# A change to a kernel

A Trainium2 kernel in raw Bass. Each change is traced through the code before it is run; then its result is given, and at the end why.

## The inputs

From the reference program:

~~~python
D_MODEL = 1024
BATCH = 1
SEQ = 256
DEPTH = 1
N_META = 16
D_MIX = 2 * D_MODEL
EPS = 1e-6
HG_WIDTH = D_MIX // 2
HG_DK = 128
HG_HEADS = HG_WIDTH // 128
HG_DV = HG_WIDTH // HG_HEADS
HG_KEY = HG_HEADS * HG_DK
HG_CHUNK = 16
M2_WIDTH = D_MIX - HG_WIDTH
M2_HEADDIM = 64
M2_HEADS = M2_WIDTH // M2_HEADDIM
M2_STATE = 128
M2_GROUPS = 2
M2_HPG = M2_HEADS // M2_GROUPS
M2_GN = M2_GROUPS * M2_STATE
M2_XBC = M2_WIDTH + 2 * M2_GN
M2_CONV = 4
M2_CHUNK = 64
DT_MIN = 1e-3
DT_MAX = 1e-1
D_FF = 2816
FFN_CONV = 3
PROJ_SIZES = (HG_KEY, HG_KEY, HG_WIDTH, HG_WIDTH, M2_WIDTH, M2_XBC, M2_HEADS)
D_PROJ = sum(PROJ_SIZES)
PROJ_SPLITS = tuple(int(v) for v in np.cumsum(PROJ_SIZES)[:-1])
GRID_W = 64
CTX_LEN = 256
CONV_WIDTH = D_MODEL // 2
RET_HEADS = 4
RET_HEAD_DIM = (D_MODEL - CONV_WIDTH) // RET_HEADS
RET_WIDTH = RET_HEADS * RET_HEAD_DIM
MIX_WIDTH = CONV_WIDTH + RET_WIDTH
RET_CHUNK = 128
ROPE_BASE = 10000.0
N_EXPERTS = 16
EC_CAPACITY_FACTOR = 2
RMS_EPS = 1e-6
def setup_inputs(seed=0):
    out = dict(first_inputs(seed))
    for name, value in second_inputs(seed + 1).items():
        if name != "x":
            out[name + "_2"] = value
    return out
def setup_inputs(seed=0):
    import zlib
    import numpy as np
    out = dict(_drawn_inputs(seed))
    spreads = {}
    factors = {'hg_lb_logits': 4.429,
     'post_ffn_g_2': 4.024,
     'conv_b_2': 3.062,
     'ret_norm_g_2': 3.85,
     'b_router_2': 4.817}
    for name, (base, spread) in spreads.items():
        noise = np.random.default_rng([zlib.crc32(name.encode()), seed]).standard_normal(out[name].shape)
        drawn = base * np.exp(spread * noise) if base else spread * noise
        out[name] = jnp.asarray(drawn.astype(out[name].dtype))
    for name, factor in factors.items():
        out[name] = (out[name] * factor).astype(out[name].dtype)
    return out
~~~

## The kernel

This version passes the check below. Parts that the changes do not touch are left out, as marked.

~~~python
from contextlib import ExitStack
import numpy as np
import concourse.bass as bass
from concourse import mybir
F32 = mybir.dt.float32
F32R = mybir.dt.float32r
U32 = mybir.dt.uint32
ACT = mybir.ActivationFunctionType
ALU = mybir.AluOpType
AX = mybir.AxisListType.X
P = 128
D = 1024
# ... lines 13 to 54 left out
for _name, _n in [("ident", P), ("rot", P), ("causal", P), ("mask", 4 * P), ("reset", 4 * T), ("sel8", 8),
# ... lines 56 to 60 left out
def constants():
# ... lines 62 to 66 left out
    put("ident", np.eye(P))
# ... lines 68 to 91 left out
        self.engine, self.sem, self.n, self.turn = engine, sem, 0, 0
# ... lines 93 to 107 left out
def build(nc, a, out):
    with ExitStack() as ctx:
# ... lines 110 to 112 left out
        def ev(name):
            if name not in sems:
                sems[name] = ctx.enter_context(nc.semaphore("s_" + name))
            return sems[name]
# ... lines 117 to 141 left out
        ps = ctx.enter_context(nc.psum_tensor("ps", [P, 8, 512], F32))
# ... lines 143 to 160 left out
        ident = cs("ident")
# ... lines 162 to 342 left out
            chunks.append((u, view))
        def kcols(u, m, n=KT):
            return slot(u)[:, 0:n * 512].rearrange("p (k c) -> p k c", c=512)[:, :, m * P:m * P + P]
        for j in SPLIT:
            chunk(f"i{j}", u_in[j // 4], kcols(u_in[j // 4], j % 4))
        for i in range(2 * FT):
            u = u_up[i // 4]
            chunk(f"f{i}", u, slot(u).rearrange("p (k s c) -> p k s c", k=KT, s=2)[:, :, i % 2, (i // 2 % 2) * P:(i // 2 % 2) * P + P])
        for k, i in DOWN:
            u = u_dn[k // 4][i]
            chunk(f"d{k}.{i}", u, kcols(u, k % 4, DK[i][1] - DK[i][0]))
        for r in range(28):
            chunk(f"q{r}", u_in2[r // 4], kcols(u_in2[r // 4], r % 4))
        def rounded(c):
            nk = chunks[c][1].shape[1]
            at = (c % HB) * KT * P
            return ring[:, RING - 1, at:at + nk * P].rearrange("p (k c) -> p k c", k=nk)
        seq = [f"x{k}" for k in range(5, KT)] + [f"y{k}" for k in range(KT)]
        for j in range(NPROJ):
            seq += ["dt"] * (j == 12) + [f"p{j}"]
        seq += ["mz0"]
        seq += [f"o{k}" for k in range(KT) if k != 3] + ["n2"]
        seq += [f"f{i}" for i in range(2 * FT)] + [f"d{k}" for k in range(KT)] + ["n4", "n3"]
        seq += [f"q{j}" for j in range(28)]
        TN = {name: i for i, name in enumerate(seq)}
        def bank_of(name):
            return ps[:, TN[name] % TB, :]
        block = ctx.enter_context(nc.Block())
        PAR_LOADS = [10, 6, 5, 1]
        @block.sync
        def _(sp):
            def load(dst, src, sem, **kw):
                sp.dma_start(dst, src, **kw).then_inc(ev(sem), 16)
            load(cst[:, 0:P], a["cst"][:, 0:P], "ident_loaded")
            load(tok[0:16, 0, :], a["meta_tokens"], "tok_loaded")
            load(tok[16:128, 0, :], a["x"][0, 0:112], "tok_loaded")
            load(tok[:, 1, :], a["x"][0, 112:240], "tok_loaded")
            load(tok[0:16, 2, :], a["x"][0, 240:256], "tok_loaded")
            def stream(u):
                if u >= RING1:
                    sp.wait_ge(ev("units_used"), u - RING1 + 1)
                for dst, src in units[u]:
                    sp.dma_start(dst, src).then_inc(slot_ready(u), 16)
            def rows(name, src):
                b, r, n = PAR[name]
                n = src.shape[0]
                load(prow[r:r + n, b, :], src, "par2_loaded" if b else "par_loaded")
            def r1(w):
                return w.rearrange("o (k p) -> (o k) p", p=P)
            def more_parameters():
                rows("fin", a["final_norm_w"].rearrange("(k p) -> k p", p=P))
                rows("ffw01", r1(a["ffn_conv_w"][0, 0:2]))
                rows("prem", r1(a["pre_mix_g_2"]))
                rows("postm", r1(a["post_mix_g_2"]))
                rows("pref", r1(a["pre_ffn_g_2"]))
                rows("postf", r1(a["post_ffn_g_2"]))
                rows("ffw2", r1(a["ffn_conv_w"][0, 2:3]))
                rows("ffb", r1(a["ffn_conv_b"]))
                rows("cw2", r1(a["conv_w_2"][0]))
                rows("cb2", r1(a["conv_b_2"]))
                rows("retn", r1(a["ret_norm_g_2"]))
                rows("bada", r1(a["b_ada_2"]))
                load(chan[:, 0, 0:1], a["m2_dt_bias"].rearrange("o h -> h o"), "small_loaded")
                load(chan[:, 0, 1:2], a["m2_a_log"].rearrange("o h -> h o"), "small_loaded")
                for half in range(2):
                    load(bcast8[64 * half:64 * half + 64, 0:8],
                         a["m2_d"].rearrange("o (k two) -> o two k", two=2)[:, half, :].to_broadcast([64, 8]), "small_loaded",
                         allow_slow_non_contiguous=True)
                load(bcast8[:, 8:24], a["b_router_2"].to_broadcast([P, 16]), "small_loaded")
                load(bcast8[:, 24:32], a["ret_decay_logit_2"].rearrange("o d h -> o (d h)").to_broadcast([P, 8]), "small_loaded")
                load(wsm[:, 0], kview(w_in)[:, :, 6656:6672], "small_loaded")
                load(wsm[:, 1], kview(a["w_router_2"][0]), "small_loaded")
            for u in range(U0):
                stream(u)
                if u == 0:
                    rows("lb0", r1(a["hg_lb_logits"][0:1]))
                    rows("lb1", r1(a["hg_lb_logits"][1:2]))
                    rows("hgn", r1(a["hg_norm_w"]))
                    rows("m2cw", r1(a["m2_conv_w"][0]))
                    rows("m2cb", r1(a["m2_conv_b"]))
# ... lines 423 to 429 stand in the diff
                    load(ctok[:], a["ctx_2"][0].rearrange("(w p) c -> p w c", p=P), "ctx_loaded")
                if u == u_dn[1][1]:
                    sp.wait_ge(ev("units_used"), u_up[-1] + 1)
                    load(dist[:].rearrange("p a b -> p (a b)"), a["dist"], "dist_loaded")
            def expert_unit(used, e, i, after=0, first=False):
                dst = None if first and i == FIRST - 1 else place(i, first)
                if i < 8:
                    w = a["w_gate_2" if i < 4 else "w_up_2"][0, after:][e]
                    src = w.rearrange("(b p k) c -> b p k c", p=P, k=2)[i % 4]
                    if dst is None:
                        sp.wait_ge(ev("units_used"), used)
                        for k in range(2):
                            sp.dma_start(parted[k], src[:, k, :]).then_inc(ev(f"extra{EXTRA - 1}_loaded"), 16)
                        return
                    dst = dst.rearrange("p (k c) -> p k c", k=2)
                else:
                    w = a["w_down_2"][0, after:].rearrange("e f c -> (e f) c")[bass.ds(e * DE, DE), :]
                    src = w.rearrange("(b p j) c -> b p j c", p=P, j=4)[i - 8]
                    dst = dst.rearrange("p (j c) -> p j c", j=4)
                sp.wait_ge(ev("units_used"), used)
                if first and len(EARLY) <= i < FIRST:
                    sp.dma_start(dst, src).then_inc(ev(f"extra{i - len(EARLY)}_loaded"), 16)
                else:
                    sp.dma_start(dst, src).then_inc(ev(f"slot{unit_slot(i, first)}_loaded"), 16)
            last_of = [[u for u in range(U0) if u % RING1 == s] for s in range(RING1)]
            for i in range(12):
                if i == len(EARLY):
                    sp.wait_ge(ev("conv_gated"), 1)
                if i < len(EARLY) - 1 or FIRST <= i < FIRST + 2:
                    expert_unit(last_of[unit_slot(i, True)][-1] + 1, 0, i, first=True)
                elif i < FIRST:
                    expert_unit(u_in2[-1] + 1, 0, i, first=True)
                else:
                    expert_unit(U0 + i - RING - EXTRA + 1, 0, i, first=True)
            for n in range(12, 12 + len(EARLY) + EXTRA + RING - 12):
                expert_unit(U0 + n - RING - EXTRA + 1, 1, n - 12)
            BEGUN = len(EARLY) + EXTRA + RING - 12
            with sp.Fori(0, NE - 2) as e:
                for i in range(BEGUN, 12 + BEGUN):
                    expert_unit(e * 12 + (12 + U0 + i - RING + 1), e, i % 12, 1 + i // 12)
            for i in range(BEGUN, 12):
                expert_unit((NE - 1) * 12 + (U0 + i - RING + 1), NE - 1, i)
            for w in range(2):
                for half in range(2):
                    s = slice(512 * half, 512 * half + 512)
                    sp.wait_ge(ev("out_ready"), 2 * w + half + 1)
                    sp.dma_start(out[0, w * P:w * P + P, s], xtok[:, w, s]).then_inc(ev("stored"), 16)
            sp.wait_ge(ev("stored"), 64)
        @block.tensor
        def _(pe):
            opened = [0]
            def open_tile(name):
                assert TN[name] == opened[0], (name, opened[0])
                if opened[0] >= TB:
                    pe.wait_ge(ev("tiles_freed"), opened[0] - TB + 1)
                opened[0] += 1
                return bank_of(name)
            def done(mm):
                mm.then_inc(ev("tiles_done"), 1)
            def weights(u):
                pe.wait_ge(slot_ready(u), ready_at[u])
            def used(u_count=1):
                pe.wait_ge(ev("tiles_done"), opened[0])
                pe.nop().then_inc(ev("units_used"), u_count)
            def group(pairs, o):
                for i, (l, r) in enumerate(pairs):
                    mm = pe.matmul(o, l, r, start=i == 0, stop=i == len(pairs) - 1)
                return mm
            def split_products(name, o, xhi, xlo, k0=0, first=True, last=True, x_ready=None, ks=None, ready="u_tiles"):
                c = CH[name]
                if c < len(SPLIT):
                    pe.wait_ge(ev("in_lo"), 1 + c + KT * (c > 0))
                else:
                    pe.wait_ge(ev("w_lo"), c - len(SPLIT) + 1)
                hi, lo = r_(rounded(c)), r_(chunks[c][1])
                nk = hi.shape[1]
                for k in ks or range(nk):
                    if x_ready is not None:
                        pe.wait_ge(ev(ready), x_ready + k + 1)
                    pe.matmul(o, hi[:, k, :], r_(xhi(k0 + k)), start=first and k == 0, stop=False)
                    mm = pe.matmul(o, hi[:, k, :], r_(xlo(k0 + k)), start=False, stop=False)
                    if k == nk - 1:
                        mm.then_inc(ev("hi_used"), 1)
                    mm = pe.matmul(o, lo[:, k, :], r_(xhi(k0 + k)), start=False, stop=last and k == nk - 1)
                return mm
            squares = [0]
            def norm_sum(name, n, src, w=ones, nk=KT):
                o = open_tile(name)
                for k in range(nk):
                    squares[0] += 1
# ... lines 520 to 527 stand in the diff
            def turn_parameters(blocks):
                for b in blocks:
                    n = PAR_ROWS[b]
                    mm = pe.transpose(ps[:, 3 if b == 0 else 4, b * P:b * P + n], prow[0:n, b, :], ident[0:n, 0:n])
                mm.then_inc(ev("par_turned"), 1)
# ... lines 533 to 545 stand in the diff
            def ada(n):
                third, part = divmod(n, 4)
                weights(u_ada[n])
                if n == 0:
                    pe.wait_ge(ev("cond_ready"), 1)
                elif part == 0:
                    pe.wait_ge(ev("mod_done"), third)
                w = slot(u_ada[n]).rearrange("p (k c) -> p k c", k=2)
                for k in range(2):
                    for j in range(4):
                        mm = pe.matmul(ps[32 * j:32 * j + 32, 3, :], cond[:, 2 * part + k, :], w[:, k, 512 * j:512 * j + 512],
                                       start=part == 0 and k == 0, stop=part == 3 and k == 1)
                if n in (9, 11):
                    mm.then_inc(ev("mod_sums"), 1)
                else:
                    mm.then_inc(ev("units_used"), 1)
            def turn_mod(third):
                pe.wait_ge(ev("mod_row"), third + 1)
                src = mrow2 if third == 2 else mrow
                for b in range(4):
                    mm = pe.matmul(ps[:, 3, 8 * b:8 * b + 8], src[:, b * P:b * P + P], cs("sel8"), start=True, stop=True)
                mm.then_inc(ev("mod_turned"), 1)
            def m2_turn_rows():
                pe.wait_ge(ev("m2_rows"), 1)
                for i, row in enumerate((1, 0, 3)):
                    for w, (t0, n) in enumerate(WINDOWS):
                        mm = pe.transpose(ps[0:n, 4, (w * 3 + i) * 16:(w * 3 + i) * 16 + 16], ch(row)[:, t0:t0 + n], ident[0:16, 0:16])
                mm.then_inc(ev("m2_rows_turned"), 1)
            def m2_turn(g):
                pe.wait_ge(ev("m2_conv"), 12)
                pe.wait_ge(ev("m2_tk"), 1)
                if g:
                    pe.wait_ge(ev("m2_out"), 4)
                for w, (t0, n) in enumerate(WINDOWS):
                    for c in range(4):
                        pe.transpose(ps[0:n, 4 + w, c * P:c * P + P], proj[:, TX + 4 * g + c, t0:t0 + n], ident)
                for w in range(2):
                    mm = pe.transpose(ps[:, 7, w * P:w * P + P], proj[:, TBM + g, w * P:w * P + P], ident)
                mm.then_inc(ev("m2_turned"), 1)
            def m2_states(g):
                pe.wait_ge(ev("m2_staged"), g + 1)
                for w in range(2):
                    s = slice(w * P, w * P + P)
                    pe.matmul(ps[:, 4, w * P:w * P + P], proj[:, TBM + g, s], proj[:, TCM + g, s], start=True, stop=True)
                pe.matmul(ps[0:16, 5, 0:16], proj[:, TBM + g, 256:T], proj[:, TCM + g, 256:T], start=True, stop=True)
                for w in range(2):
                    mm = pe.matmul(ps[:, 6 + w, :], m2_b[:, w, :], m2_xe[:, w, :], start=True, stop=True)
                mm.then_inc(ev("m2_update"), 1)
            def m2_spread(q):
                pe.wait_ge(ev("m2_group"), q // 2 + 1)
                pe.wait_ge(ev("m2_tk"), 1)
                if q % 2:
                    pe.wait_ge(ev("m2_out"), 2 * q)
                for w, (t0, n) in enumerate(WINDOWS):
                    for j in range(4):
                        hd = 4 * q + j
                        mm = pe.matmul(ps[:, (4, 5, 7)[w], j * n:j * n + n], r_(m2_pick[:, hd:hd + 1]).to_broadcast([48, P]),
                                       r_(m2_halves[:, t0:t0 + n]), start=True, stop=True)
                mm.then_inc(ev("m2_a"), 1)
            def m2_heads(q):
                pe.wait_ge(ev("m2_pc"), q + 1)
                if q:
                    pe.wait_ge(ev("m2_out"), 2 * q)
                for pair in range(2):
                    def each(product):
                        for hh in range(2):
                            j = 2 * pair + hh
                            mm = product(ps[64 * hh:64 * hh + 64, 6 + pair, :], j, slice((4 * (q % 2) + j) * M2P, (4 * (q % 2) + j + 1) * M2P))
                        return mm
                    each(lambda o, j, c: pe.matmul(o[:, 0:128], m2_x[:, 0, c], m2P0[:, j, :], start=True, stop=True))
                    each(lambda o, j, c: pe.matmul(o[:, 128:256], m2_x[:, 1, c], m2P1[:, j, :], start=True, stop=False))
                    each(lambda o, j, c: pe.matmul(o[:, 128:256], m2_S[:, 0, c], m2C[:, j, 0:128], start=False, stop=True))
                    each(lambda o, j, c: pe.matmul(o[:, 256:T], m2_x[0:16, 2, c], m2P2[:, j, :], start=True, stop=False))
                    mm = each(lambda o, j, c: pe.matmul(o[:, 256:T], m2_S[:, 1, c], m2C[:, j, 128:144], start=False, stop=True))
                    mm.then_inc(ev("m2_y"), 1)
            def hg_turn(h):
                b = h % 2
                pe.wait_ge(ev("hg_staged"), h + 1)
                if h:
                    pe.wait_ge(ev("hg_gated"), h)
                else:
                    pe.wait_ge(ev("m2_out"), 8)
                for w, (t0, n) in enumerate(WINDOWS):
                    pe.transpose(ps[0:n, 6, w * P:w * P + P], proj[:, TI + h, t0:t0 + n], ident)
                for w in range(2):
                    mm = pe.transpose(ps[:, 7, w * P:w * P + P], hg_D[:, b, 3, w * P:w * P + P], ident)
                mm.then_inc(ev("hg_turned"), 1)
                keys = [hg_K0[:, b], hg_D[:, b, 0, :], hg_D[:, b, 1, :], hg_D[:, b, 2, :]]
                for l in range(4):
                    q = hg_B[:, b, max(l - 1, 0), :]
                    for w in range(2):
                        s = slice(w * P, w * P + P)
                        pe.matmul(ps[:, 4 + l // 2, (l % 2) * 256 + w * P:(l % 2) * 256 + w * P + P], keys[l][:, s], q[:, s], start=True, stop=True)
                pe.wait_ge(ev("hg_v"), h + 1)
                pe.matmul(ps[0:16, 6, 384:400], hg_K0[:, b, 256:T], hg_B[:, b, 0, 256:T], start=True, stop=True).then_inc(ev("hg_scores"), 1)
                pe.wait_ge(ev("hg_ke"), h + 1)
                for w in range(2):
                    mm = pe.matmul(ps[:, 7, w * P:w * P + P], hg_ke[:, w, :], hg_v[:, w, :], start=True, stop=True)
                mm.then_inc(ev("hg_update"), 1)
            def hg_out(h):
                b = h % 2
                pe.wait_ge(ev("hg_masked"), h + 1)
                pe.matmul(ps[:, 6, 0:128], hg_v[:, 0, :], hg_P[:, 0, :], start=True, stop=True)
                group([(hg_v[:, 1, :], hg_P[:, 1, :]), (hg_S[:, 0, :], hg_B[:, b, 3, 128:256])], ps[:, 6, 128:256])
                pe.matmul(ps[:, 6, 256:T], hg_v[0:16, 2, :], hg_P2[0:16, :], start=True, stop=False)
                pe.matmul(ps[:, 6, 256:T], hg_S[:, 1, :], hg_B[:, b, 3, 256:T], start=False, stop=True).then_inc(ev("hg_out"), 1)
            def hg_mean(h):
                pe.wait_ge(ev("hg_squared"), h + 1)
                if h == 0:
                    pe.wait_ge(ev("mod_done"), 2)
                elif h < HEADS - 1:
                    pe.wait_ge(ev("hg_log_mean"), h)
                pe.matmul(ps[:, 7 if h == HEADS - 1 else 3, 0:T], ones1[:], hg_sq, start=True, stop=True).then_inc(ev("hg_mean"), 1)
            def hgrn(j):
                h = (j - 32) // 3
                if j >= 32 and h < HEADS:
                    (hg_turn, hg_out, hg_mean)[(j - 32) % 3](h)
            for j in range(NPROJ):
                n, m = divmod(j, 4)
                if j == 12:
# ... lines 666 to 672 stand in the diff
                    m2_turn_rows()
                if j in (17, 24):
                    m2_turn((17, 24).index(j))
                if j in (18, 25):
                    m2_states((18, 25).index(j))
                if j in (21, 23, 28, 30):
                    m2_heads((21, 23, 28, 30).index(j))
                if j in (19, 21, 26, 28):
                    m2_spread((19, 21, 26, 28).index(j))
                hgrn(j)
                if j == 18:
                    turn_mod(0)
                if j == 22:
                    ada(4)
                o = open_tile(f"p{j}")
                if m == 0:
                    weights(u_in[n])
                if j in SPLIT:
                    mm = split_products(f"i{j}", o[:, 0:T], lambda k: uin(0, k), lambda k: uin(1, k),
                                        x_ready=1 if j == SPLIT[0] else None, ready="in_lo")
                w = kcols(u_in[n], m)
                for k in range(KT):
                    if j in SPLIT:
                        continue
                    if j == 32 and k == 6:
                        turn_mod(1)
                    if j == 0:
                        pe.wait_ge(ev("u_full"), k + 1)
                    mm = pe.matmul(o[:, 0:T], w[:, k, :], uT[:, k, :], start=k == 0, stop=k == KT - 1)
                done(mm)
                if j == 0:
                    pe.wait_ge(ev("par_loaded"), 16 * (PAR_LOADS[0] - 1))
                    pe.wait_ge(ev("start_steps"), 3)
                    pe.wait_ge(ev("stream_tiles"), KT)
                    turn_parameters([0])
                    pe.wait_ge(ev("cst_loaded"), 16)
                if m == 3:
                    used()
                    if n < 8 and n != 4:
                        ada(n)
            def out_products(k, o, blocks, first=False, last=False):
                cb, m = divmod(k, 4)
                for n, b in enumerate(blocks):
                    half, i = divmod(b, KT)
                    if half:
                        pe.wait_ge(ev("m2_normed"), 1 + i // 4)
                    else:
                        pe.wait_ge(ev("hg_head"), i + 1)
                    weights(u_out[cb][half])
                    x = proj[:, (TZ if half else TQ) + i, KEPT0:T]
                    mm = pe.matmul(o[:, 0:KEPT], kcols(u_out[cb][half], m)[:, i, :], x,
                                   start=first and n == 0, stop=last and n == len(blocks) - 1)
                return mm
            def out_used():
                pe.nop().then_inc(ev("units_used"), 2)
            early = []
            def three(blocks, first=False, last=False):
                for k in range(3):
                    if first:
                        early.append(open_tile(f"o{k}"))
                    mm = out_products(k, early[k], blocks, first, last)
                return mm
            hgrn(52)
            norm_sum("mz0", T, lambda k: proj[:, TX + k, :], ones4, 4)
            three(range(0, 4), first=True)
            hgrn(53)
            three(range(4, 6))
            hgrn(54)
            pe.wait_ge(ev("hg_log_mean"), HEADS - 1)
            for k in range(4):
                squares[0] += 1
                pe.wait_ge(ev("squares"), squares[0])
                mm = pe.matmul(ps[:, 3, 0:T], ones4[:], proj[:, TX + 4 + k, :], start=k == 0, stop=k == 3)
            mm.then_inc(ev("mz1_done"), 1)
            three(range(8, 12))
            three(range(12, 14))
            hgrn(55)
            three(range(14, 16))
            out_products(3, ps[:, 3, :], [0, 1, 2, 3, 4, 5] + list(range(8, 16)), first=True)
            three([6])
# ... lines 753 to 791 left out
            for i in range(FT):
# ... lines 793 to 798 left out
                if 13 <= i <= 16:
# ... lines 800 to 804 left out
                    for kk in range(2):
                        for w_ in range(2):
                            mm = pe.transpose(ps[:, 4 + c % 2, kk * L + w_ * P:kk * L + w_ * P + P],
                                              ctok[:, w_, (2 * c + kk) * P:(2 * c + kk) * P + P], ident)
# ... lines 809 to 832 left out
            def spread_rows(gain, bank):
                for k in range(KT):
                    mm = pe.matmul(ps[:, bank + k // 4, (k % 4) * P:(k % 4) * P + P], gain[:, k:k + 1].to_broadcast([P, P]), ident,
# ... lines 836 to 860 left out
            def turn_v(h):
# ... lines 862 to 864 left out
                for t in range(4):
                    mm = pe.transpose(ps[:, 6 + h % 2, t * P:t * P + P], pv[:, h, t * P:t * P + P], ident)
# ... lines 867 to 887 left out
            def stream_to_tokens(w):
# ... lines 889 to 893 left out
                for k in range(KT):
                    mm = pe.transpose(ps[:, 4 + k // 4, (k % 4) * P:(k % 4) * P + P], xT(k)[:, w * P:w * P + P], ident)
# ... lines 896 to 926 left out
            def stream_to_channels(w):
                for half in range(2):
# ... lines 929 to 931 left out
                    for m in range(4):
                        k = 4 * half + m
                        mm = pe.transpose(ps[:, half, m * P:m * P + P], xtok[:, w, k * P:k * P + P], ident)
# ... lines 935 to 955 left out
            for w in range(2):
                pe.wait_ge(ev("router_steps"), 2 + w + 1)
                mm = pe.transpose(ps[0:16, 3, 128 + w * P:128 + w * P + P], aff[:, w, :], ident)
            mm.then_inc(ev("router_products"), 1)
            pick = ident.rearrange("p (a k) -> p k a", k=2)
# ... lines 961 to 968 left out
            for w in range(2):
                mm = pe.transpose(ps[:, 3, w * 16:w * 16 + 16], rtk[0:16, 3, w * P:w * P + P], ident[0:16, 0:16])
# ... lines 971 to 982 left out
            def expert(e, first=False, last=False):
# ... lines 984 to 986 left out
                for w in range(2):
                    mm = pe.transpose(ps[:, 3, 256 + w * P:256 + w * P + P], sg4[:, w].rearrange("p j s -> p (j s)"), ident)
# ... lines 989 to 1003 left out
                for b in range(4):
                    mm = pe.transpose(ps[:, 2, b * P:b * P + P], he.rearrange("p (c j) -> p j c", j=4)[:, b, :], ident)
# ... lines 1006 to 1031 left out
        def _(act):
# ... lines 1033 to 1341 left out
        def _(pool):
            for c, (_, w) in enumerate(chunks):
# ... lines 1344 to 1348 left out
        def _(dve):
# ... lines 1350 to 1441 left out
            def dt_rows():
# ... lines 1443 to 1457 left out
                st(tt(r_(m2_pick), ident[0:48, 0:16], ident[0:48, 32:48], ALU.add))
# ... lines 1459 to 1538 left out
                st.wait()
                dve.nop().then_inc(ev("m2_normed"), 1)
            reset = cs("reset").rearrange("p (l t) -> p l t", l=4)
            mask = cs("mask").bitcast(U32).rearrange("p (l r) -> p l r", l=4)
            def hg_cumulate(h):
                b = h % 2
                dve.wait_ge(ev("proj_tiles"), 16 if h < 4 else 32)
                st(ts(hg_k, proj[:, h + TF_, :], noml[:, h:h + 1], oml[:, h:h + 1], ALU.mult, ALU.add))
                dve.wait_ge(ev("hg_log"), h + 1)
                for l in range(4):
                    st(dve.tensor_tensor_scan(hg_B[:, b, l, :], reset[:, l, :], hg_lf, 0.0, ALU.mult, ALU.add))
                st.wait()
                for l, w in enumerate(LEVELS):
                    B = hg_B[:, b, l, 0:256].rearrange("p (c w) -> p c w", w=w)
                    st(tt(hg_D[:, b, l, :].rearrange("p (c w) -> p c w", w=w),
                          B[:, :, w - 1:w].to_broadcast([P, 256 // w, w]), B, ALU.subtract))
                st.wait()
                dve.nop().then_inc(ev("hg_b"), 1)
            def hg_decay(h):
                b = h % 2
                dve.wait_ge(ev("hg_exp"), h + 1)
                st(dve.tensor_copy(small[:, 120 + b:121 + b], hg_B[:, b, 3, 255:256]))
                st(tt(hg_K0[:, b], hg_K0[:, b], hg_k, ALU.mult))
                st(tt(hg_D[:, b], hg_D[:, b], hg_k[:, 0:256].unsqueeze(1).to_broadcast([P, 4, 256]), ALU.mult))
                st.wait()
                dve.wait_ge(ev("proj_tiles"), 24 if h < 4 else 40)
                st.link(tt(hg_B[:, b], hg_B[:, b], proj[:, h + TQ, :].unsqueeze(1).to_broadcast([P, 4, T]), ALU.mult))
                dve.nop().then_inc(ev("hg_staged"), 1)
            def hg_values(h):
                dve.wait_ge(ev("hg_turned"), h + 1)
                st(dve.tensor_copy(hg_v[:, 0:2, :], ps[:, 6, 0:256].rearrange("p (w c) -> p w c", w=2)))
                st(dve.tensor_copy(hg_v[0:16, 2, :], ps[0:16, 6, 256:384]))
                st.wait()
                dve.nop().then_inc(ev("hg_v"), 1)
            def hg_mask(h):
                dve.wait_ge(ev("hg_scores"), h + 1)
                for l in range(4):
                    st.link(dve.copy_predicated(hg_P, mask[:, l, :].unsqueeze(1).to_broadcast([P, 2, P]),
                                                ps[:, 4 + l // 2, (l % 2) * 256:(l % 2) * 256 + 256].rearrange("p (w r) -> p w r", w=2)))
                st.link(dve.copy_predicated(hg_P2[0:16, :], mask[0:16, 0, 0:16], ps[0:16, 6, 384:400]))
            def hg_states(h):
                dve.wait_ge(ev("hg_update"), h + 1)
                st.link(dve.tensor_copy(hg_S[:, 0, :], ps[:, 7, 0:128]))
                st.link(stt(hg_S[:, 1, :], hg_S[:, 0, :], small[:, 120 + h % 2:121 + h % 2], ps[:, 7, 128:256], ALU.mult, ALU.add))
                dve.nop().then_inc(ev("hg_masked"), 1)
            def hg_gate(h):
                dve.wait_ge(ev("hg_squared"), h + 1)
                dve.wait_ge(ev("proj_tiles"), 28 if h < 4 else 44)
                stt(proj[:, h + TQ, :], ps[:, 6, 0:T], pc("hgn", h), proj[:, h + TG, :], ALU.mult, ALU.mult).then_inc(ev("hg_gated"), 1)
            def hg_finish(h):
                dve.wait_ge(ev("hg_inverse"), h + 1)
                dve.wait_ge(ev("hg_gated"), h + 1)
                tt(proj[:, h + TQ, :], proj[:, h + TQ, :], hg_inv, ALU.mult).then_inc(ev("hg_head"), 1)
            def hgrn(j):
                h = (j - 32) // 3
                if j < 32 or h >= HEADS:
                    return
                if (j - 32) % 3 == 0:
                    hg_values(h)
                    hg_mask(h)
                    hg_states(h)
                    if h == 0:
                        mod_add(1)
                    if h + 1 < HEADS:
                        hg_cumulate(h + 1)
                if (j - 32) % 3 == 1:
                    hg_gate(h)
                    if h:
                        hg_finish(h - 1)
                    if h + 1 < HEADS:
                        hg_decay(h + 1)
                if (j - 32) % 3 == 2 and h == HEADS - 1:
                    hg_finish(h)
            for j in range(NPROJ):
                n, m = divmod(j, 4)
                if j + 3 in SPLIT and j + 3 > SPLIT[1]:
                    in_rest(j + 3)
                if 1 <= j <= 12:
                    conv(j - 1)
                if j in (16, 32):
# ... lines 1619 to 1625 stand in the diff
                    st.wait()
                if j == 12:
                    dt_rows()
                if j == 16:
                    m2_tokens()
                if j in (17, 24):
                    m2_stage((17, 24).index(j))
                if j in (18, 25):
                    m2_masks((18, 25).index(j))
                if j in (21, 23, 28, 30):
                    m2_outputs((21, 23, 28, 30).index(j))
                if j in (19, 21, 26, 28):
                    m2_scores((19, 21, 26, 28).index(j))
                if j == 30:
                    dve.wait_ge(ev("m2_out"), 8)
                    st(dve.memset(hg_P, 0.0))
                    st.link(dve.memset(hg_P2, 0.0))
                    hg_cumulate(0)
                    hg_decay(0)
                hgrn(j)
                if j == 48:
                    m2_gate(0)
            m2_gate(1)
            hgrn(52)
            m2_norm(0)
            hgrn(53)
            hgrn(54)
            m2_norm(1)
            hgrn(55)
            def add_tile(name, k, t0):
                if name == "o3":
                    dve.wait_ge(ev("o3_done"), 1)
                    st.link(tt(hT[:, k, t0:T], hT[:, k, t0:T], ps[:, 3, 0:T - t0], ALU.add))
                    dve.nop().then_inc(ev("stream_tiles"), 1)
                    return
                dve.wait_ge(ev("tiles_done"), TN[name] + 1)
                if name == "o0":
                    dve.wait_ge(ev("tiles_freed"), TN[name])
                tt(hT[:, k, t0:T], hT[:, k, t0:T], bank_of(name)[:, 0:T - t0], ALU.add).then_inc(ev("tiles_freed"), 1)
                dve.wait_ge(ev("tiles_freed"), TN[name] + 1)
                dve.nop().then_inc(ev("stream_tiles"), 1)
            for k in range(KT):
                add_tile(f"o{k}", k, KEPT0)
                if 1 <= k < KT - 1:
                    dve.wait_ge(ev("squares"), KT + k + 1)
                    ins = tt(uT[:, 0, 0:KEPT], uT[:, 0, 0:KEPT], uT[:, k, 0:KEPT], ALU.add)
                    if k < KT - 2:
                        st.link(ins)
            ins.then_inc(ev("norm2_sums"), 1)
            inverse_root(KEPT)
            for k in range(KT + 1):
                if k < KT:
                    scaled("norm2", k, KEPT0)
                if k:
                    dve.wait_ge(ev("u_hi"), KT + k)
                    tt(r_(uT[:, k - 1, 0:KEPT]), uT[:, k - 1, 0:KEPT], f_(uhi2[:, k - 1, :]), ALU.subtract).then_inc(ev("u_tiles"), 1)
            gain = small[:, 128:144].rearrange("p (k c) -> p k c", c=2)
            def act_rest(i):
                dve.wait_ge(ev("act_hi"), i + 1)
                tt(r_(act_[:, i, :]), act_[:, i, :], f_(act_hi[:, i, :]), ALU.subtract).then_inc(ev("ffn_act"), 1)
            for i in range(FT):
                for s in range(2):
                    m = s * FT + i
                    dve.wait_ge(ev("ffn_tap"), 2 * i + s + 1)
                    o, x = fc[:, i % 2, s, :], bank_of(f"f{2 * i + s}")
                    st.link(stt(o, x[:, 1:L + 1], pc("ffw01", 44 + m), o, ALU.mult, ALU.add))
                    st.link(stt(o, x[:, 0:L], pc("ffw01", m), o, ALU.mult, ALU.add))
                    dve.nop().then_inc(ev("tiles_freed"), 1)
                    dve.nop().then_inc(ev("ffn_conv"), 1)
                dve.wait_ge(ev("ffn_silu"), i + 1)
                tt(act_[:, i, :], fc[:, i % 2, 0, :], fc[:, i % 2, 1, :], ALU.mult).then_inc(ev("act_full"), 1)
                if i:
                    act_rest(i - 1)
                if 14 <= i <= 17:
                    c = i - 14
                    dve.wait_ge(ev("ctx_turned"), c + 1)
                    dve.tensor_copy(hx[:, 2 * c:2 * c + 2, L:2 * L], ps[:, 4 + c % 2, :].rearrange("p (k c) -> p k c", k=2)).then_inc(ev("ctx_copied"), 1)
                if i == 15:
                    tt(gain5, mod[:, 16:24, 0], pc("postm", 0, 8), ALU.mult).then_inc(ev("tail_ready"), 1)
                if i == 12:
# ... lines 1706 to 1954 left out
~~~

## The check

Each version is built for the chip and then run in the instruction-level simulator with its race detector on. The run must end, and the outputs must be finite and agree with the reference within bounds. A version can fail by a data race, a semaphore race, a deadlock, NaN or inf, wrong values, a read of memory that it has not written, or a refusal by the build. The simulator fills memory that was never written with NaN and refuses most reads of bytes that still belong to an earlier tile.

## Change 1, to the kernel above

~~~diff
--- before.py
+++ after.py
@@ -423,7 +423,7 @@
                     rows("m2n", r1(a["m2_norm_w"]))
                     rows("norm2", r1(a["norm2_w"]))
                     load(cst[:, P:NCST], a["cst"][:, P:NCST], "cst_loaded")
-                if u == 1:
+                if u == 3:
                     more_parameters()
                 if u == u_up[6]:
                     sp.wait_ge(ev("out_done"), 1)
@@ -520,8 +520,12 @@
                     pe.wait_ge(ev("squares"), squares[0])
                     mm = pe.matmul(o[:, 0:n], w[:], src(k), start=k == 0, stop=k == nk - 1)
                 done(mm)
+            def keep_busy(o, n):
+                for _ in range(n):
+                    pe.matmul(o[:, 384:512], ident, ident, start=True, stop=True)
             def stream_tile(k):
                 o = open_tile(f"x{k}") if k >= 5 else ps[:, 3 + k, :]
+                keep_busy(o, 1)
                 for w, (t0, n) in enumerate(WINDOWS):
                     mm = pe.transpose(o[:, t0:t0 + n], tok[0:n, w, k * P:k * P + P], ident[0:n, 0:n])
                 mm.then_inc(ev("tiles_done" if k >= 5 else "x_turned"), 1)
@@ -533,13 +537,16 @@
             pe.wait_ge(ev("ident_loaded"), 16)
             pe.wait_ge(ev("norm1_loaded"), 16)
             pe.transpose(ps[:, 3, 0:8], prow[0:8, 0, :], ident[0:8, 0:8]).then_inc(ev("par_turned"), 1)
+            keep_busy(ps[:, 7, :], 11)
             pe.wait_ge(ev("tok_loaded"), 64)
             pe.wait_ge(ev("start_steps"), 3)
             for k in range(KT):
                 stream_tile(k)
-            pe.wait_ge(ev("start_steps"), 4)
             for k in range(KT):
                 o = open_tile(f"y{k}")
+                keep_busy(o, 1 if k else 5)
+                if k == 0:
+                    pe.wait_ge(ev("start_steps"), 4)
                 for w, (t0, n) in enumerate(WINDOWS):
                     mm = pe.transpose(o[:, t0:t0 + n], normed[0:n, w, k * P:k * P + P], ident[0:n, 0:n])
                 done(mm)
@@ -666,7 +673,7 @@
                     pe.wait_ge(ev("small_loaded"), 16 * 8)
                     o = open_tile("dt")
                     done(group([(wsm[:, 0, k, :], uT[:, k, :]) for k in range(KT)], o[0:16, 0:T]))
-                if j == 3:
+                if j == 9:
                     pe.wait_ge(ev("par2_loaded"), 16 * sum(PAR_LOADS[1:]))
                     turn_parameters([1, 2, 3])
                 if j == 16:
@@ -1619,7 +1626,7 @@
                     mod_row((16, 32).index(j))
                 if j == 19:
                     mod_add(0)
-                if j == 4:
+                if j == 10:
                     dve.wait_ge(ev("par_turned"), 3)
                     for b in (1, 2, 3):
                         st(dve.tensor_copy(par[:, b * P:b * P + PAR_ROWS[b]], ps[:, 4, b * P:b * P + PAR_ROWS[b]]))
~~~

### Trace

1. The hunks, in order.
 - SP: `more_parameters()` moves from `u == 1` to `u == 3`. It loads prow blocks, chan, bcast8 and wsm, with semaphores `par2_loaded` and `small_loaded`.
 - PE: new `keep_busy(o, n)`, n matmuls of ident by ident into `o[:, 384:512]`. `stream_tile` calls it once per k.
 - PE: 11 such matmuls into bank 7 after the first transpose. The y loop opens its tile, calls keep_busy with 5 or 1, and waits `start_steps` 4 only after that, for k = 0.
 - PE: `turn_parameters([1, 2, 3])` moves from j == 3 to j == 9 (bank 4, `par_turned`).
 - DVE: the copy out of bank 4 into `par` moves from j == 4 to j == 10.

2. Load counts. The `more_parameters` rows are fin, ffw01, prem, postm, pref, postf, ffw2, ffb, cw2, cb2, retn, bada: twelve. PE waits for `16 * sum(PAR_LOADS[1:])` = 16 * (6+5+1) = 192 = 12 * 16. Is any of them in block 0, which j == 0 awaits? ffw01 is 2 * 44 = 88 rows; with fin 8 and four gains of 8 it makes 128, the six loads of block 1. ffw2, ffb, cw2, cb2 and retn are the five of block 2, and bada is the one of block 3. All twelve therefore fit `par2_loaded`, and the `par_loaded` wait of 144 does not depend on the moved call. The two further loads that 144 needs stand in lines left out, untouched.

3. `small_loaded`: two chan loads, two bcast8 halves, two more bcast8, two wsm, eight in all. The printed wait, `16 * 8`, stands before the dt tile at j == 12. All eight are still issued once, and the wait asks for the full total, so no partial completion can meet it.

4. Can SP stall before u == 3 in a cycle? `stream(u)` waits only for `u >= RING1`, with count `u - RING1 + 1`. The value of RING1 is left out. Even in the tight case RING1 = 3, u = 3 needs `units_used` 1, which PE gives after j == 3 through `used()`. PE no longer waits `par2_loaded` at j == 3; it waits at j == 9, after that release. The loads follow and PE continues. With a larger ring there is no wait at all. No cycle is found here.

5. PE and DVE around j == 9. PE: `par2_loaded`, the transposes of blocks 1, 2, 3 into `ps[:, 4, 128:512]`, `par_turned` to 3, then p9. DVE at j == 10 runs `conv(9)`, which needs p9, and then waits `par_turned` 3. PE's turn comes before p9 and needs nothing from that DVE iteration. The earlier increments are the norm1 transpose (1) and `turn_parameters([0])` (2), both from PE, so 3 means the third group. The count is unambiguous.

6. Bank 4 between the old and the new place. First user: `stream_tile(1)`, bank 3 + 1 = 4. Its reader is closed before the j == 0 turn by `pe.wait_ge(ev("stream_tiles"), KT)`, still present. From j = 3 to 9 PE's extra traffic is `ada`, written to bank 3. The open_tile banks must stay clear of 3 to 7, as stream_tile uses those directly while x5 to x7 are open; TB itself is left out, but it did not change. Next user of bank 4: `m2_turn_rows`, at j == 16, columns 0 to 143, overlapping block 1's columns 128 to 143. It waits `m2_rows`, whose rows come out of the stage begun with `dt_rows()` at DVE's j == 12. DVE's copy at j == 10 ends with `st.wait()` ahead of that. The new copy is two iterations before it, so the reader is finished before the overwrite.

7. Does anything read par blocks 1 to 3 before DVE's j == 10? DVE's printed early work is `conv` (m2cw, loaded with block 0's group) and `in_rest`. The modulation add, which would use bada, is at j == 19. norm2, hgn and the lb rows are loaded at u == 0. postm and ffw01 are read in the FFN stage, long after. Reads by ACT are left out. Whether prow's bytes are reused by projections 3 to 8 is also in lines left out; no printed line shows an alias.

8. keep_busy operands. ident is `cst[:, 0:P]`, F32, 128 by 128, in SBUF; the output is 128 columns, 512 bytes, inside one 2 KiB bank. The write is TensorE to PSUM in fp32, legal. The bytes of ident: `pe.wait_ge(ev("ident_loaded"), 16)` stands above the first call, so all of it has landed.

9. Bank 7 with 11 matmuls before `start_steps` 3. Is there another engine in bank 7 then? The norm1 transpose is in bank 3, and its reader works there. Printed bank 7 users (m2_turn, hg_turn and others) come much later, and stream_tile(4) is on PE itself, in order behind. Only same-engine writes meet. The Trainium skill states that matmuls start and complete in program order.

10. stream_tile k = 0: keep_busy writes bank 3, columns 384 to 511, while the norm1 result was in columns 0 to 7. A bank collision with the reader would count even on disjoint columns. The passing code puts its transposes into bank 3 after `start_steps` 3; the new matmul is after the same wait, so it takes the place of the first protected write. For k = 4, bank 7 sees only PE. For k = 5 to 7, `open_tile` runs before keep_busy. The increment for each stays on the last transpose, so a reader starts after both.

11. Columns and bits. T = 272, so the transposes fill 0 to 271 and the filler 384 to 511; no overlap. The Trainium skill says a `start` clears has_written over the whole bank, not data. No accumulation group is open in these banks: transposes are single writes, and later groups open with start=True. Nothing printed reads 384 to 511 before rewriting: norm_sum and the projections use 0:T.

12. The y loop. y0 has TN 3. If its bank was used by an x tile, `open_tile` waits `tiles_freed` first, then five fillers write. Could `start_steps` 4 have been what protected that bank? The freed count is the reader's release of the bank; `start_steps` 4 gates the contents of `normed`, which the fillers do not read. The real transposes of `normed` still follow the wait. For k = 1 to 7 the wait has already passed, and each filler follows its own open_tile. Waiting `tiles_freed` before `start_steps` changes only the order of two waits on PE, with no PE increment between them, so a deadlock cannot come from it. Fillers give no increments, so `tiles_done` counts hold.

13. Weighing. No printed line gives a fault. The riskiest new access is the five fillers into y0's bank ahead of `start_steps` 4, closed by the `tiles_freed` wait in `open_tile`; next is the late bank 4 copy, closed by `st.wait()` before `dt_rows()`. What remains is hidden reuse of prow and hidden ACT reads of par. The forecast is a pass.

Verdict before the run: it passes the check (chance of passing: 88 in 100).

### Result

The version passed the check. It also gave the right result on a Trainium2 chip.

## Why change 1 passed

A near version failed with a data race:

~~~text
PsumBankConflict: PSUM bank conflict (core 0): Activation READ(ps) and the earlier PE WRITE(ps) both use PSUM bank 7, partitions 0-31, and nothing orders them: the earlier instruction is PE instruction #53 and engine Activation is only synchronized with PE instructions through #43.
Prior Instruction I-427 :  PE Matmult out=[dt.float32@ps_set+3968:[[4096, 128], [1, 128]]] in=[dt.float32@cst_set:[[2024, 128], [1, 128]], dt.float32@cst_set:[[2024, 128], [1, 128]]] start_tensor_calc=True stop_tensor_calc=True tile_size=(128, 128) tile_position=(0, 0) 
[cut]
~~~

From that version to this one:

~~~diff
--- before.py
+++ after.py
@@ -521,6 +521,10 @@
                     mm = pe.matmul(o[:, 0:n], w[:], src(k), start=k == 0, stop=k == nk - 1)
                 done(mm)
+            def keep_busy(o, n):
+                for _ in range(n):
+                    pe.matmul(o[:, 384:512], ident, ident, start=True, stop=True)
             def stream_tile(k):
                 o = open_tile(f"x{k}") if k >= 5 else ps[:, 3 + k, :]
+                keep_busy(o, 1)
                 for w, (t0, n) in enumerate(WINDOWS):
                     mm = pe.transpose(o[:, t0:t0 + n], tok[0:n, w, k * P:k * P + P], ident[0:n, 0:n])
@@ -534,21 +538,17 @@
             pe.wait_ge(ev("norm1_loaded"), 16)
             pe.transpose(ps[:, 3, 0:8], prow[0:8, 0, :], ident[0:8, 0:8]).then_inc(ev("par_turned"), 1)
-            def keep_busy(n):
-                for _ in range(n):
-                    pe.matmul(ps[:, 7, 384:512], ident, ident, start=True, stop=True)
-            keep_busy(11)
+            keep_busy(ps[:, 7, :], 11)
             pe.wait_ge(ev("tok_loaded"), 64)
             pe.wait_ge(ev("start_steps"), 3)
             for k in range(KT):
                 stream_tile(k)
-                keep_busy(1)
-            keep_busy(5)
-            pe.wait_ge(ev("start_steps"), 4)
             for k in range(KT):
                 o = open_tile(f"y{k}")
+                keep_busy(o, 1 if k else 5)
+                if k == 0:
+                    pe.wait_ge(ev("start_steps"), 4)
                 for w, (t0, n) in enumerate(WINDOWS):
                     mm = pe.transpose(o[:, t0:t0 + n], normed[0:n, w, k * P:k * P + P], ident[0:n, 0:n])
                 done(mm)
-                keep_busy(1)
             def ada(n):
                 third, part = divmod(n, 4)
~~~

The most fragile place is a filler that shares a PSUM bank with a tile another engine reads. Here `keep_busy(o, 1)` stands inside `stream_tile`, before the transposes, and `mm.then_inc(...)` is on the last transpose. The Trainium skill says matmuls complete in program order, so a reader released by that increment starts after the filler. For y tiles, `open_tile(f"y{k}")` comes first, with its `tiles_freed` wait when a bank is reused. The 11 early fillers into bank 7 also precede `stream_tile(4)`, the first printed producer there.

The near version called `keep_busy(1)` after `stream_tile(k)`, always into `ps[:, 7, 384:512]`. Tile x4 lies in bank 3 + 4 = 7. Once its `x_turned` increment was out, a later filler wrote that bank with nothing ordering it against the reader. The message names a PE write at `ps_set+3968` = 7 * 512 + 384 and an Activation read of bank 7, synchronized only through PE #43, against #53. Which filler is #53 is not named; one after x4's transposes is likely.

Disjoint columns do not help: the rule, from the skill and the message, goes by bank and 32-partition quadrant. Moving the fillers into `o`, ahead of the transposes, removed those late writes.

The trace in hindsight. The forecast was right. Step 10 decided it: fillers precede the transposes, and "The increment for each stays on the last transpose". It said this only for k = 5 to 7, though k = 0 to 4 hold the same way through `x_turned`. Step 10's "For k = 4, bank 7 sees only PE" is too broad: no printed line has another engine in bank 7 before that filler, but Activation reads bank 7 in the near run. Step 12's order of `open_tile` before the fillers covers the y tiles. Steps 4, 7 and 12 rested on left-out RING1, prow and par uses, and TB; the pass met no fault from them in the checked run.

To carry over. When dummy matmuls are added between real PSUM tiles, check by bank and quadrant that each filler is issued after that bank's release wait and before the increment that lets another engine read it, even at disjoint columns.
